# A change to a kernel

A Trainium2 kernel in Tile. Each change is traced through the code before it is run; then its result is given, and at the end why.

## The inputs

From the reference program:

~~~python
D_MODEL = 1024
BATCH = 1
SEQ = 1024
DEPTH = 1
CHUNK = 64
N_MEM = 256
N_MIXERS = 3
MIXER_W = D_MODEL
GDN_DK = 128
GDN_DV = 128
GDN_HEADS = MIXER_W // GDN_DV
GDN_KW = GDN_HEADS * GDN_DK
GDN_VW = GDN_HEADS * GDN_DV
GDN_QKV = 2 * GDN_KW + GDN_VW
CONV_K = 4
ML_DQK = 64
ML_DV = 128
ML_HEADS = MIXER_W // ML_DV
ML_KW = ML_HEADS * ML_DQK
ML_VW = ML_HEADS * ML_DV
SB_DH = 64
SB_HEADS = MIXER_W // SB_DH
SB_W = SB_HEADS * SB_DH
SB_BLOCK = 128
MEM_HEADS = 4
MEM_DH = 128
MEM_W = MEM_HEADS * MEM_DH
MIX_W = MIXER_W + MEM_W
GDN_IN = GDN_QKV + GDN_VW + 2 * GDN_HEADS + MEM_W
ML_IN = 2 * ML_KW + 2 * ML_VW + 2 * ML_HEADS + MEM_W
SB_IN = 3 * SB_W + MEM_W
D_FF = -(-8 * D_MODEL // (3 * 256)) * 256
N_GDN = (DEPTH + 2) // N_MIXERS
N_ML = (DEPTH + 1) // N_MIXERS
N_SB = DEPTH // N_MIXERS
EPS = 1e-6
kernel_name = "hybrid_gdn_mlstm_stickbreak_mem_trunk"
_drawn_inputs = setup_inputs
def setup_inputs(seed: int = 0) -> dict:
    key = jax.random.key(seed)
    ks = jax.random.split(key, 24)
    dt = jnp.exp(jax.random.uniform(ks[14], (N_GDN, GDN_HEADS), jnp.float32,
                                    minval=math.log(1e-3), maxval=math.log(1e-1)))
    return {
        "x": jax.random.normal(ks[0], (BATCH, SEQ, D_MODEL), jnp.float32),
        "mem": jax.random.normal(ks[1], (BATCH, N_MEM, D_MODEL), jnp.float32),
        "mem_norm": _gain(ks[2], (D_MODEL,)),
        "norm_pre_mix": _gain(ks[3], (DEPTH, D_MODEL)),
        "norm_post_mix": _gain(ks[4], (DEPTH, D_MODEL)),
        "norm_pre_ffn": _gain(ks[5], (DEPTH, D_MODEL)),
        "norm_post_ffn": _gain(ks[6], (DEPTH, D_MODEL)),
        "w_mem_kv": _w(ks[7], (DEPTH, D_MODEL, 2 * MEM_W), D_MODEL),
        "w_out": _w(ks[8], (DEPTH, MIX_W, D_MODEL), MIX_W),
        "w_ffn_in": _w(ks[9], (DEPTH, D_MODEL, 2 * D_FF), D_MODEL),
        "w_ffn_out": _w(ks[10], (DEPTH, D_FF, D_MODEL), D_FF),
        "gdn_w_in": _w(ks[11], (N_GDN, D_MODEL, GDN_IN), D_MODEL),
        "gdn_conv": _w(ks[12], (N_GDN, CONV_K, GDN_QKV), CONV_K),
        "gdn_a_log": jnp.log(jax.random.uniform(ks[13], (N_GDN, GDN_HEADS), jnp.float32, minval=1.0, maxval=16.0)),
        "gdn_dt_bias": dt + jnp.log(-jnp.expm1(-dt)),
        "gdn_out_norm": _gain(ks[15], (N_GDN, GDN_DV)),
        "ml_w_in": _w(ks[16], (N_ML, D_MODEL, ML_IN), D_MODEL),
        "ml_i_bias": 0.1 * jax.random.normal(ks[17], (N_ML, ML_HEADS), jnp.float32),
        "ml_f_bias": jax.random.uniform(ks[18], (N_ML, ML_HEADS), jnp.float32, minval=3.0, maxval=6.0),
        "ml_out_norm": _gain(ks[19], (N_ML, ML_DV)),
        "sb_w_in": _w(ks[20], (N_SB, D_MODEL, SB_IN), D_MODEL),
    }
def setup_inputs(seed=0):
    import zlib
    import numpy as np
    out = dict(_drawn_inputs(seed))
    spreads = {}
    factors = {'mem_norm': 8.0,
     'norm_post_mix': 3.5,
     'norm_pre_ffn': 3.261,
     'norm_post_ffn': 16.415,
     'gdn_out_norm': 20.37}
    for name, (base, spread) in spreads.items():
        noise = np.random.default_rng([zlib.crc32(name.encode()), seed]).standard_normal(out[name].shape)
        drawn = base * np.exp(spread * noise) if base else spread * noise
        out[name] = __import__('jax').numpy.asarray(drawn.astype(out[name].dtype))
    for name, factor in factors.items():
        out[name] = (out[name] * factor).astype(out[name].dtype)
    return out
~~~

## The kernel

This version passes the check below. Parts that the changes do not touch are left out, as marked.

~~~python
from contextlib import ExitStack
import numpy as np
import concourse.bass as bass
import concourse.tile as tile
from concourse import mybir
from concourse._compat import with_exitstack
F32 = mybir.dt.float32
F32R = mybir.dt.float32r
F16 = mybir.dt.float16
AF = mybir.ActivationFunctionType
ALU = mybir.AluOpType
AX = mybir.AxisListType
P = 128
S = 1024
D = 1024
NT = S // P
ND = D // P
H = 8
MH = 4
NM = 256
DFF = 2816
NF = DFF // P
HF = 512
EPS = 1e-6
# ... lines 25 to 37 stand in the diff
    y_d = [dram.tile([P, S], F32, name=f"y_d{i}") for i in range(H + MH)]
    km_d = [dram.tile([P, NM], F32, name=f"km_d{i}") for i in range(MH)]
    vm_d = [dram.tile([P, HF], F32, name=f"vm_d{i}") for i in range(2)]
    h_d = [dram.tile([P, D], F32, name=f"h_d{i}") for i in range(NT)]
    def load_const(src, shape, dt, name):
        t = const.tile(shape, dt, name=name)
        nc.sync.dma_start(t, src)
        return t
    ident = load_const(a["ident"], [P, P], F32, "ident_sb")
    gcol = load_const(a["gcols"], [P, 3, ND], F32, "gcols_sb")
# ... lines 48 to 50 left out
    def rstd_into(dst, ss, scale, w):
        t = small.tile([P, 8], F32, tag="rs", name="rs", bufs=3)
        nc.gpsimd.tensor_scalar(out=t[:, :w], in0=ss, scalar1=scale, scalar2=EPS,
                                op0=ALU.mult, op1=ALU.add)
        nc.gpsimd.tensor_tensor(out=dst, in0=t[:, :w], in1=mhalf[:, :w], op=ALU.pow)
    small = ctx.enter_context(tc.tile_pool(name="small", bufs=2))
    def split(raw, shape, hitag, lotag, hb=None, lb=None, lo_eng=None):
# ... lines 58 to 62 left out
    def load_split(src, shape=(P, ND, P), zero_cols=None):
# ... lines 64 to 74 left out
    for _ in range(2):
# ... lines 76 to 79 left out
    def next_w(idx=[0]):
        while len(wq) < min(idx[0] + 1 + AHEAD, len(specs)):
            kind, src = specs[len(wq)]
            wq.append(load_split(src, shape={"v": (P, 2, HF), "r": (P, D)}.get(kind, (P, ND, P)),
                                 zero_cols=16 if kind == "ab" else None))
        idx[0] += 1
        return wq[idx[0] - 1]
    def mm3(ps, whi, wlo, uhi, ulo, first, last):
        nc.tensor.matmul(ps, whi, uhi, start=first, stop=False)
        nc.tensor.matmul(ps, whi, ulo, start=False, stop=False)
        nc.tensor.matmul(ps, wlo, uhi, start=False, stop=last)
    s1 = ExitStack()
# ... lines 92 to 100 stand in the diff
        for dt in range(ND):
            pt = gbank("pt")
            for n in range(nt):
                nc.tensor.transpose(pt[:, n * P:(n + 1) * P], xn[n][:, dt * P:(dt + 1) * P], ident)
            g = gcol[:, gi, dt:dt + 1]
            w = nt * P
            nc.scalar.activation(hi_of(dt), pt[:, :w], AF.Copy, scale=g)
            nc.vector.scalar_tensor_tensor(out=lo_of(dt), in0=pt[:, :w], scalar=g,
                                           in1=hi_of(dt).bitcast(F32),
# ... lines 110 to 118 stand in the diff
        xs = []
        for n in range(4):
            t = xp.tile([P, D], F32, tag="xin", name="xin", bufs=8)
            nc.sync.dma_start(t, a["x"][(hf * 4 + n) * P:(hf * 4 + n + 1) * P, :])
            rms_rows(t, t)
            xs.append(t)
        norm_transpose(xs, 0, lambda dt: uhi[hf][:, dt, :], lambda dt: ulo[hf][:, dt, :], 4)
    tri = load_const(a["tri"], [P, P], F32, "tri_sb")
    ident16 = load_const(a["ident16"], [P, P], F16, "ident16_sb")
    lvmask = load_const(a["lvmask"], [P, len(LEVELS), 64], F16, "lvmask_sb")
    mu = load_const(a["mu"], [P, P], F16, "mu_sb")
    convw = load_const(a["convw"], [P, 24, 4], F32, "convw_sb")
    onorm = load_const(a["onorm"], [P, 1], F32, "onorm_sb")
    alog = load_const(a["alog"].broadcast_to([P, H]), [P, H], F32, "alog_sb")
    dtb = load_const(a["dtb"].broadcast_to([P, H]), [P, H], F32, "dtb_sb")
    ones = const.tile([P, P], F32, name="ones_sb")
# ... lines 135 to 149 stand in the diff
    ab = xp.tile([P, 16, NT], F32, tag="abt", name="abt", bufs=1)
    nc.vector.tensor_copy(ab, pab[:, :16 * NT].rearrange("p (n c) -> p c n", c=16))
    a_in = ab[:, 0:H, :]
    b_in = ab[:, H:2 * H, :]
    shp = [P, H, NT]
    def ct(name):
        return const.tile(shp, F32, name=name)
    def tmp(name):
        return xp.tile(shp, F32, tag=name, name=name, bufs=1)
    beta, neg_eg, eg_last, eg_tot, gc = ct("beta"), ct("neg_eg"), ct("eg_last"), ct("eg_tot"), ct("gc")
    t1 = tmp("t1")
    nc.scalar.activation(t1, b_in, AF.Exp, scale=-1.0)
# ... lines 162 to 184 left out
    pg = gbank("pg")
# ... lines 186 to 201 left out
    mp = xp
# ... lines 203 to 211 left out
    for hm in range(MH):
        whi, wlo = next_w()
        pk = gbank("pkm")
# ... lines 215 to 220 left out
    for d2 in range(ND // 2):
        whi, wlo = next_w()
        for k in range(2):
            dt = d2 * 2 + k
            for m in range(2):
                mh_ = mhi[:, dt, m * P:(m + 1) * P]
                ml_ = mlo[:, dt, m * P:(m + 1) * P]
                nc.tensor.matmul(pvm[m], mh_, whi[:, k, :], start=(dt == 0), stop=False)
                nc.tensor.matmul(pvm[m], mh_, wlo[:, k, :], start=False, stop=False)
                nc.tensor.matmul(pvm[m], ml_, whi[:, k, :], start=False, stop=(dt == ND - 1))
    for m in range(2):
        vm = mp.tile([P, HF], F32, tag="vm", name="vm")
        nc.vector.tensor_copy(vm, pvm[m])
        nc.sync.dma_start(vm_d[m], vm)
    s0.close()
# ... lines 236 to 255 stand in the diff
        for j in (2, 1, 0):
            nc.vector.scalar_tensor_tensor(out=cf, in0=cb[:, 1 + j:1 + j + S], scalar=w[:, j:j + 1],
                                           in1=cf, op0=ALU.mult, op1=ALU.add)
# ... lines 259 to 515 stand in the diff
        nc.sync.dma_start(t, a["grows"][i:i + 1, :].broadcast_to([P, D]))
        grow.append(t)
    uhi = [bp.tile([P, ND, HF], F32R, name=f"u2hi{i}") for i in range(2)]
    ulo = [bp.tile([P, ND, HF], F32R, name=f"u2lo{i}") for i in range(2)]
# ... lines 520 to 533 stand in the diff
            for n in range(4):
                ts_ = slice(n * P, (n + 1) * P)
                for d in range(2):
                    ds_ = slice(d * HF, (d + 1) * HF)
                    o = acc[n][d]
# ... lines 539 to 589 stand in the diff
            wh = fp.tile([P, D], F32R, tag="woh", name="woh", bufs=3)
            wl = fp.tile([P, D], F32R, tag="wol", name="wol", bufs=3)
            nc.scalar.copy(wh, raw)
            nc.gpsimd.tensor_tensor(out=wl, in0=raw, in1=wh.bitcast(F32), op=ALU.subtract)
            wos[k] = (wh, wl)
        last = gi == len(GROUPS) - 1
        for n in range(NT):
            ts_ = slice(n * P, (n + 1) * P)
            acc = [gbank(f"fo{d}") for d in range(2)]
            for k in range(k0, k1):
                for d in range(2):
                    ds_ = slice(d * HF, (d + 1) * HF)
                    gh, gl = gts[k]
                    wh, wl = wos[k]
                    nc.tensor.matmul(acc[d], gh[:, ts_], wh[:, ds_], start=(k == k0), stop=False)
                    nc.tensor.matmul(acc[d], gh[:, ts_], wl[:, ds_], start=False, stop=False)
                    nc.tensor.matmul(acc[d], gl[:, ts_], wh[:, ds_], start=False, stop=(k == k1 - 1))
            for d in range(2):
                ds_ = slice(d * HF, (d + 1) * HF)
                if gi == 0:
                    nc.vector.tensor_copy(facc[n][:, ds_], acc[d])
                else:
                    nc.vector.tensor_tensor(out=facc[n][:, ds_], in0=acc[d], in1=facc[n][:, ds_], op=ALU.add)
            if last:
# ... lines 614 to 622 stand in the diff
                nc.vector.tensor_tensor(out=hr, in0=facc[n], in1=hr, op=ALU.add)
                nc.sync.dma_start(out[n * P:(n + 1) * P, :], hr)
def _layout(inp):
    g = {k: np.asarray(inp[k]) for k in
         ("x", "mem", "mem_norm", "norm_pre_mix", "norm_post_mix", "norm_pre_ffn", "norm_post_ffn",
# ... lines 628 to 630 left out
    def tiles(w):
        k, n = w.shape
# ... lines 633 to 640 left out
    mu = np.eye(P, dtype=np.float16)
# ... lines 642 to 682 left out
~~~

## The check

Each version is built for the chip and then run in the instruction-level simulator with its race detector on. The run must end, and the outputs must be finite and agree with the reference within bounds. A version can fail by a data race, a semaphore race, a deadlock, NaN or inf, wrong values, a read of memory that it has not written, or a refusal by the build. The simulator fills memory that was never written with NaN and refuses most reads of bytes that still belong to an earlier tile. Tile gives a tile its slot at its first write; tiles of one tag take their slots in the order in which the code first writes them, while other ready work may be reordered; a deadlock over slots is found when the kernel is built.

## Change 1, to the kernel above

~~~diff
--- before.py
+++ after.py
@@ -25,13 +25,14 @@
 MEM_SCALE = 128 ** -0.5
 LEVELS = (2, 4, 8, 16, 32, 64)
 AHEAD = 2
-KORD = list(range(H, H + MH)) + list(range(H))
+KORD = list(range(H + MH))
 GROUPS = ((0, 2), (2, 4), (4, 7), (7, 10), (10, 13), (13, 16), (16, 19), (19, 22))
 @with_exitstack
 def trunk_kernel(ctx: ExitStack, tc: tile.TileContext, a: dict, out: bass.AP):
     nc = tc.nc
     PS = bass.MemoryType.PSUM
     const = ctx.enter_context(tc.tile_pool(name="const", bufs=1))
+    ps = ctx.enter_context(tc.tile_pool(name="ps", bufs=1, space=PS))
     wp = ctx.enter_context(tc.tile_pool(name="wp", bufs=2))
     dram = ctx.enter_context(tc.tile_pool(name="dram", bufs=1, space=bass.MemoryType.DRAM))
     grow_d = dram.tile([H * NT, P], F32, name="grow_d")
@@ -92,9 +93,10 @@
     up = s1.enter_context(tc.tile_pool(name="up", bufs=1))
     uhi = [up.tile([P, ND, HF], F32R, name=f"uhi{i}") for i in range(2)]
     ulo = [up.tile([P, ND, HF], F32R, name=f"ulo{i}") for i in range(2)]
-    ps1 = s1.enter_context(tc.tile_pool(name="ps1", bufs=2, space=PS))
     def gbank(name):
-        return ps1.tile([P, HF], F32, tag="g", name=name, bufs=4)
+        return ps.tile([P, HF], F32, tag="g", name=name, bufs=6)
+    def pbank(name):
+        return ps.tile([P, HF], F32, tag="pj", name=name, bufs=2)
     s0 = ExitStack()
     xp = s0.enter_context(tc.tile_pool(name="xp", bufs=2, side="right"))
     def norm_transpose(xn, gi, hi_of, lo_of, nt):
@@ -110,9 +112,9 @@
                                            op0=ALU.mult, op1=ALU.subtract)
     def rms_rows(src_tile, xn):
         junk = xp.tile([P, D], F32, tag="xj", name="xj")
-        ss = small.tile([P, 1], F32, tag="ss", name="ss", bufs=4)
+        ss = small.tile([P, 1], F32, tag="ss", name="ss", bufs=6)
         nc.scalar.activation(junk, src_tile, AF.Square, accum_out=ss)
-        rs = small.tile([P, 1], F32, tag="rstd", name="rstd", bufs=4)
+        rs = small.tile([P, 1], F32, tag="rstd", name="rstd", bufs=6)
         rstd_into(rs, ss, 1.0 / D, 1)
         nc.vector.tensor_scalar(out=xn, in0=src_tile, scalar1=rs, scalar2=None, op0=ALU.mult)
     for hf in range(2):
@@ -135,15 +137,15 @@
     nc.gpsimd.memset(ones, 1.0)
     def proj():
         whi, wlo = next_w()
-        ps = ps1.tile([P, S], F32, tag="pj", name="pj")
         for hf in range(2):
+            pj = pbank("pj")
             for dt in range(ND):
-                mm3(ps[:, hf * HF:(hf + 1) * HF], whi[:, dt, :], wlo[:, dt, :],
-                    uhi[hf][:, dt, :], ulo[hf][:, dt, :], dt == 0, dt == ND - 1)
-        return ps
-    ps_ab = proj()
+                mm3(pj, whi[:, dt, :], wlo[:, dt, :], uhi[hf][:, dt, :], ulo[hf][:, dt, :],
+                    dt == 0, dt == ND - 1)
+            yield hf, pj
     ab_c = xp.tile([16, S], F32, tag="abc", name="abc", bufs=1)
-    nc.scalar.copy(ab_c, ps_ab[:16, :])
+    for hf, pj in proj():
+        nc.scalar.copy(ab_c[:, hf * HF:(hf + 1) * HF], pj[:16, :])
     pab = gbank("pab")
     for n in range(NT):
         nc.tensor.transpose(pab[:, n * 16:(n + 1) * 16], ab_c[:, n * P:(n + 1) * P], ident[:16, :16])
@@ -236,20 +238,26 @@
     hp = s1.enter_context(tc.tile_pool(name="hp", bufs=1, side="right", reuse_waits="tile"))
     s1p = ExitStack()
     pp = s1p.enter_context(tc.tile_pool(name="pp", bufs=2, side="right", reuse_waits="tile"))
+    C4 = 4
     zt = []
     for i, b in enumerate(LEVELS):
-        z = hp.tile([P, S], F16, name=f"zlev{i}")
+        z = hp.tile([P, C4, P], F16, name=f"zlev{i}")
         nc.gpsimd.memset(z, 0.0)
         zt.append(z)
-    def u4(pool, tag, dt=F32, bufs=None, name=None):
-        return pool.tile([P, NT, P], dt, tag=tag, name=name or tag, bufs=bufs)
+    def u4(tag, bufs, dt=F32, name=None):
+        return hp.tile([P, C4, P], dt, tag=tag, name=name or tag, bufs=bufs)
     def flat(t):
         return t.rearrange("p n c -> p (n c)")
-    def conv_silu(ps, ct_i):
+    def b3(t):
+        return t.rearrange("p (n c) -> p n c", c=P)
+    def bc(col):
+        return col.unsqueeze(2).broadcast_to([P, C4, P])
+    def conv_silu(ct_i):
         cb = pp.tile([P, S + 4], F32, tag="cb", name="cb")
         nc.gpsimd.memset(cb[:, 0:4], 0.0)
-        nc.scalar.copy(cb[:, 4:], ps)
-        cv = u4(pp, "cv", bufs=4)
+        for hf, pj in proj():
+            nc.scalar.copy(cb[:, 4 + hf * HF:4 + (hf + 1) * HF], pj)
+        cv = pp.tile([P, NT, P], F32, tag="cv", name="cv", bufs=4)
         cf = flat(cv)
         w = convw[:, ct_i, :]
         nc.vector.tensor_scalar(out=cf, in0=cb[:, 4:], scalar1=w[:, 3:4], scalar2=None, op0=ALU.mult)
@@ -259,257 +267,261 @@
         nc.scalar.activation(cf, cf, AF.Silu)
         return cv
     def transposes(src, name):
-        res = []
-        for hf in range(2):
-            pt = gbank(name)
-            for n in range(4):
-                nc.tensor.transpose(pt[:, n * P:(n + 1) * P], src[:, hf * 4 + n, :], ident)
-            res.append(pt)
-        return res
-    def b3(t):
-        return t.rearrange("p (n c) -> p n c", c=P)
-    def bc(col, n0, n1):
-        return col[:, n0:n1].unsqueeze(2).broadcast_to([P, n1 - n0, P])
-    def stats(pts):
-        sq = u4(hp, "sq")
-        for hf in range(2):
-            nc.scalar.activation(flat(sq)[:, hf * HF:(hf + 1) * HF], pts[hf], AF.Square)
-        ss = small.tile([P, NT], F32, tag="ss8", name="ss8", bufs=3)
-        nc.vector.tensor_reduce(out=ss, in_=sq, axis=AX.X, op=ALU.add)
+        pt = gbank(name)
+        for n in range(C4):
+            nc.tensor.transpose(pt[:, n * P:(n + 1) * P], src[:, n, :], ident)
+        return pt
+    def sumsq(pt):
+        ss = small.tile([P, C4], F32, tag="ss8", name="ss8", bufs=4)
+        junk = u4("sq", 2, name="junk")
+        for n in range(C4):
+            nc.scalar.activation(junk[:, n, :], pt[:, n * P:(n + 1) * P], AF.Square, accum_out=ss[:, n:n + 1])
         return ss
-    def head(h):
-        kT = conv_silu(proj(), 8 + h)
-        pk = transposes(kT, "pk")
-        rk = small.tile([P, NT], F32, tag="rk", name="rk")
-        rstd_into(rk, stats(pk), 1.0, NT)
-        kh = u4(hp, "kh")
-        for hf in range(2):
-            nc.vector.tensor_tensor(out=kh[:, hf * 4:hf * 4 + 4, :], in0=b3(pk[hf]),
-                                    in1=bc(rk, hf * 4, hf * 4 + 4), op=ALU.mult)
-        khT = u4(hp, "khT")
+    def p_k(h, st):
+        st["kT"] = conv_silu(8 + h)
+    def p_vq(h, st):
+        st["vT"] = conv_silu(16 + h)
+        st["qT"] = conv_silu(h)
+    def p_z(h, st):
+        zs = pp.tile([P, S], F32, tag="zs", name="zs")
+        for hf, pj in proj():
+            nc.scalar.activation(zs[:, hf * HF:(hf + 1) * HF], pj, AF.Silu)
+        st["zs"] = zs
+    def k_chain(h, hf, hd, st):
+        n0 = hf * C4
+        pk = transposes(hd["kT"][:, n0:n0 + C4, :], "pk")
+        rk = small.tile([P, C4], F32, tag="rk", name="rk")
+        rstd_into(rk, sumsq(pk), 1.0, C4)
+        kh = u4("kh", 1)
+        nc.vector.tensor_tensor(out=kh, in0=b3(pk), in1=bc(rk), op=ALU.mult)
+        khT = u4("khT", 3)
         pkt = transposes(kh, "pkt")
-        for hf in range(2):
-            nc.scalar.copy(flat(khT)[:, hf * HF:(hf + 1) * HF], pkt[hf])
-        kg = u4(hp, "kg")
-        nc.gpsimd.tensor_tensor(out=kg, in0=kh, in1=bc(eg_last[:, h, :], 0, NT), op=ALU.mult)
-        gr = u4(hp, "gr")
-        nc.sync.dma_start(flat(gr), grow_d[h * NT:(h + 1) * NT, :].rearrange("n i -> (n i)").unsqueeze(0).broadcast_to([P, S]))
-        E = u4(hp, "E")
-        nc.gpsimd.tensor_tensor(out=E, in0=gr, in1=bc(gc[:, h, :], 0, NT), op=ALU.subtract)
-        nc.gpsimd.affine_select(out=E, in_=E, pattern=[[0, NT], [1, P]], compare_op=ALU.is_ge,
+        nc.scalar.copy(flat(khT), pkt)
+        kg = u4("kg", 3)
+        nc.gpsimd.tensor_tensor(out=kg, in0=kh, in1=bc(eg_last[:, h, n0:n0 + C4]), op=ALU.mult)
+        gr = u4("gr", 3)
+        nc.sync.dma_start(flat(gr), grow_d[h * NT + n0:h * NT + n0 + C4, :].rearrange("n i -> (n i)")
+                          .unsqueeze(0).broadcast_to([P, HF]))
+        E = u4("E", 3)
+        nc.gpsimd.tensor_tensor(out=E, in0=gr, in1=bc(gc[:, h, n0:n0 + C4]), op=ALU.subtract)
+        nc.gpsimd.affine_select(out=E, in_=E, pattern=[[0, C4], [1, P]], compare_op=ALU.is_ge,
                                 fill=-30000.0, base=0, channel_multiplier=-1)
         nc.scalar.activation(flat(E), flat(E), AF.Exp)
         nc.scalar.activation(flat(gr), flat(gr), AF.Exp)
-        at = u4(hp, "sq", name="at")
-        for hf in range(2):
-            pkk = gbank("pkk")
-            for n in range(4):
-                m = hf * 4 + n
-                nc.tensor.matmul(pkk[:, n * P:(n + 1) * P], khT[:, m, :], khT[:, m, :], start=True, stop=True)
-            for n in range(4):
-                m = hf * 4 + n
-                nc.vector.scalar_tensor_tensor(out=at[:, m, :], in0=pkk[:, n * P:(n + 1) * P],
-                                               scalar=beta[:, h, m:m + 1], in1=E[:, m, :],
-                                               op0=ALU.mult, op1=ALU.mult)
-        nc.gpsimd.affine_select(out=at, in_=at, pattern=[[0, NT], [1, P]], compare_op=ALU.not_equal,
+        at = u4("sq", 2, name="at")
+        pkk = gbank("pkk")
+        for n in range(C4):
+            nc.tensor.matmul(pkk[:, n * P:(n + 1) * P], khT[:, n, :], khT[:, n, :], start=True, stop=True)
+        for n in range(C4):
+            nc.vector.scalar_tensor_tensor(out=at[:, n, :], in0=pkk[:, n * P:(n + 1) * P],
+                                           scalar=beta[:, h, n0 + n:n0 + n + 1], in1=E[:, n, :],
+                                           op0=ALU.mult, op1=ALU.mult)
+        nc.gpsimd.affine_select(out=at, in_=at, pattern=[[0, C4], [1, P]], compare_op=ALU.not_equal,
                                 fill=1.0, base=0, channel_multiplier=-1)
-        ah = u4(hp, "ah", F16)
-        al = u4(hp, "al", F16)
+        ah = u4("ah", 2, F16)
+        al = u4("al", 2, F16)
         nc.scalar.copy(flat(ah), flat(at))
-        nc.vector.tensor_tensor(out=flat(al), in0=flat(at), in1=flat(ah), op=ALU.subtract)
-        U = u4(hp, "U", F16)
-        T = u4(hp, "T", F16)
-        nc.vector.tensor_tensor(out=U, in0=ah, in1=mu.unsqueeze(1).broadcast_to([P, NT, P]), op=ALU.mult)
+        nc.gpsimd.tensor_tensor(out=flat(al), in0=flat(at), in1=flat(ah), op=ALU.subtract)
+        st.update(khT=khT, kg=kg, gr=gr, E=E, ah=ah, al=al)
+    def inverse(h, hf, hd, st):
+        ah, al = st["ah"], st["al"]
+        U = u4("U", 2, F16)
+        T = u4("T", 2, F16)
+        nc.vector.tensor_tensor(out=U, in0=ah, in1=mu.unsqueeze(1).broadcast_to([P, C4, P]), op=ALU.mult)
         ptt = gbank("ptt").bitcast(F16)
-        for n in range(NT):
+        for n in range(C4):
             nc.tensor.transpose(ptt[:, n * P:(n + 1) * P], U[:, n, :], ident16)
-        nc.scalar.copy(flat(T), ptt)
+        nc.scalar.copy(flat(T), ptt[:, :HF])
         for i, b in enumerate(LEVELS):
-            def even(t, n=None):
-                if n is None:
-                    return flat(t).rearrange("p (m two b) -> p m two b", two=2, b=b)[:, :, 0, :]
-                return t[:, n, :].rearrange("p (m two b) -> p m two b", two=2, b=b)[:, :, 0, :]
-            def odd(t, n=None):
-                if n is None:
-                    return flat(t).rearrange("p (m two b) -> p m two b", two=2, b=b)[:, :, 1, :]
-                return t[:, n, :].rearrange("p (m two b) -> p m two b", two=2, b=b)[:, :, 1, :]
-            Z = zt[i].rearrange("p (n c) -> p n c", c=P)
+            def half(t, k):
+                v = flat(t) if len(t.shape) == 3 else t
+                return v.rearrange("p (m two b) -> p m two b", two=2, b=b)[:, :, k, :]
+            Z = zt[i]
             pz = gbank("pz")
-            for n in range(NT):
-                nc.tensor.matmul(pz[:, n * 64:(n + 1) * 64], ah[:, n, :], even(T, n), start=True, stop=True)
+            for n in range(C4):
+                nc.tensor.matmul(pz[:, n * 64:(n + 1) * 64], ah[:, n, :], half(T[:, n, :], 0), start=True, stop=True)
             nc.vector.tensor_tensor(
                 out=Z.rearrange("p n (m two b) -> p n m two b", two=2, b=b)[:, :, :, 0, :],
-                in0=pz.rearrange("p (n m b) -> p n m b", n=NT, b=b),
-                in1=lvmask[:, i, :].rearrange("p (m b) -> p m b", b=b).unsqueeze(1).broadcast_to([P, NT, 64 // b, b]),
+                in0=pz[:, :C4 * 64].rearrange("p (n m b) -> p n m b", n=C4, b=b),
+                in1=lvmask[:, i, :].rearrange("p (m b) -> p m b", b=b).unsqueeze(1)
+                .broadcast_to([P, C4, 64 // b, b]),
                 op=ALU.mult)
             pT = gbank("pT")
-            for n in range(NT):
-                nc.tensor.matmul(pT[:, n * 64:(n + 1) * 64], U[:, n, :], even(Z, n), start=True, stop=True)
+            for n in range(C4):
+                nc.tensor.matmul(pT[:, n * 64:(n + 1) * 64], U[:, n, :], half(Z[:, n, :], 0), start=True, stop=True)
             pU = gbank("pU")
-            for n in range(NT):
-                nc.tensor.matmul(pU[:, n * 64:(n + 1) * 64], Z[:, n, :], odd(U, n), start=True, stop=True)
-            nc.vector.tensor_tensor(out=even(T), in0=pT.rearrange("p (m b) -> p m b", b=b), in1=even(T), op=ALU.add)
-            nc.vector.tensor_tensor(out=odd(U), in0=pU.rearrange("p (m b) -> p m b", b=b), in1=odd(U), op=ALU.add)
-        e16 = u4(hp, "e16", F16)
-        for hf in range(2):
-            pe = gbank("pe")
-            for n in range(4):
-                m = hf * 4 + n
-                nc.tensor.matmul(pe[:, n * P:(n + 1) * P], ah[:, m, :], T[:, m, :], start=True, stop=False)
-                nc.tensor.matmul(pe[:, n * P:(n + 1) * P], al[:, m, :], T[:, m, :], start=False, stop=True)
-            nc.vector.tensor_tensor(out=e16[:, hf * 4:hf * 4 + 4, :],
-                                    in0=ident.unsqueeze(1).broadcast_to([P, 4, P]), in1=b3(pe), op=ALU.subtract)
-        v1 = u4(hp, "v1", F16)
-        for hf in range(2):
-            pv = gbank("pv")
-            for n in range(4):
-                m = hf * 4 + n
-                nc.tensor.matmul(pv[:, n * P:(n + 1) * P], e16[:, m, :], U[:, m, :], start=True, stop=True)
-            nc.vector.tensor_tensor(out=v1[:, hf * 4:hf * 4 + 4, :], in0=b3(pv), in1=U[:, hf * 4:hf * 4 + 4, :], op=ALU.add)
-        uf = u4(hp, "uf")
-        for hf in range(2):
-            pv = gbank("pv2")
-            for n in range(4):
-                m = hf * 4 + n
-                nc.tensor.matmul(pv[:, n * P:(n + 1) * P], e16[:, m, :], v1[:, m, :], start=True, stop=True)
-            nc.vector.tensor_tensor(out=uf[:, hf * 4:hf * 4 + 4, :], in0=b3(pv), in1=U[:, hf * 4:hf * 4 + 4, :], op=ALU.add)
-        vT = conv_silu(proj(), 16 + h)
-        pvt = transposes(vT, "pvt")
-        vt = u4(hp, "vt")
-        for hf in range(2):
-            nc.scalar.copy(flat(vt)[:, hf * HF:(hf + 1) * HF], pvt[hf])
-        qT = conv_silu(proj(), h)
+            for n in range(C4):
+                nc.tensor.matmul(pU[:, n * 64:(n + 1) * 64], Z[:, n, :], half(U[:, n, :], 1), start=True, stop=True)
+            nc.vector.tensor_tensor(out=half(T, 0), in0=pT[:, :C4 * 64].rearrange("p (m b) -> p m b", b=b),
+                                    in1=half(T, 0), op=ALU.add)
+            nc.vector.tensor_tensor(out=half(U, 1), in0=pU[:, :C4 * 64].rearrange("p (m b) -> p m b", b=b),
+                                    in1=half(U, 1), op=ALU.add)
+        e16 = u4("e16", 1, F16)
+        pe = gbank("pe")
+        for n in range(C4):
+            nc.tensor.matmul(pe[:, n * P:(n + 1) * P], ah[:, n, :], T[:, n, :], start=True, stop=False)
+            nc.tensor.matmul(pe[:, n * P:(n + 1) * P], al[:, n, :], T[:, n, :], start=False, stop=True)
+        nc.vector.tensor_tensor(out=e16, in0=ident.unsqueeze(1).broadcast_to([P, C4, P]), in1=b3(pe), op=ALU.subtract)
+        v1 = u4("v1", 1, F16)
+        pv = gbank("pv")
+        for n in range(C4):
+            nc.tensor.matmul(pv[:, n * P:(n + 1) * P], e16[:, n, :], U[:, n, :], start=True, stop=True)
+        nc.vector.tensor_tensor(out=v1, in0=b3(pv), in1=U, op=ALU.add)
+        uf = u4("uf", 2)
+        pv = gbank("pv2")
+        for n in range(C4):
+            nc.tensor.matmul(pv[:, n * P:(n + 1) * P], e16[:, n, :], v1[:, n, :], start=True, stop=True)
+        nc.vector.tensor_tensor(out=uf, in0=b3(pv), in1=U, op=ALU.add)
+        st["uf"] = uf
+    def vq(h, hf, hd, st):
+        n0 = hf * C4
+        pvt = transposes(hd["vT"][:, n0:n0 + C4, :], "pvt")
+        vt = u4("vt", 2)
+        nc.scalar.copy(flat(vt), pvt)
+        qT = hd["qT"][:, n0:n0 + C4, :]
         pq = transposes(qT, "pq")
-        rq = small.tile([P, NT], F32, tag="rq", name="rq")
-        rstd_into(rq, stats(pq), 1.0, NT)
-        for hf in range(2):
-            pqk = gbank("pqk")
-            for n in range(4):
-                m = hf * 4 + n
-                nc.tensor.matmul(pqk[:, n * P:(n + 1) * P], khT[:, m, :], qT[:, m, :], start=True, stop=True)
-            nc.vector.tensor_tensor(out=E[:, hf * 4:hf * 4 + 4, :], in0=b3(pqk), in1=E[:, hf * 4:hf * 4 + 4, :], op=ALU.mult)
-        nc.vector.tensor_tensor(out=flat(gr), in0=flat(qT), in1=flat(gr), op=ALU.mult)
-        pz_ = proj()
-        zs = u4(pp, "zs")
-        nc.scalar.activation(flat(zs), pz_, AF.Silu)
-        st = None
-        os_ = u4(hp, "os")
-        osq = u4(hp, "sq", name="osq")
-        po = None
-        for n in range(NT):
-            if n % 4 == 0:
-                po = gbank("po")
+        rq = small.tile([P, C4], F32, tag="rq", name="rq", bufs=4)
+        rstd_into(rq, sumsq(pq), 1.0, C4)
+        khT, E, gr = st["khT"], st["E"], st["gr"]
+        pqk = gbank("pqk")
+        for n in range(C4):
+            nc.tensor.matmul(pqk[:, n * P:(n + 1) * P], khT[:, n, :], qT[:, n, :], start=True, stop=True)
+        nc.vector.tensor_tensor(out=E, in0=b3(pqk), in1=E, op=ALU.mult)
+        nc.gpsimd.tensor_tensor(out=gr, in0=qT, in1=gr, op=ALU.mult)
+        st.update(vt=vt, rq=rq)
+    def scan(h, hf, hd, st):
+        khT, E, gr, kg, uf, vt = (st[k] for k in ("khT", "E", "gr", "kg", "uf", "vt"))
+        po = gbank("po")
+        for c in range(C4):
+            n = hf * C4 + c
+            S0 = hd.get("S")
             pc = gbank("pc")
             if n == 0:
                 r = vt[:, 0, :]
             else:
-                nc.tensor.matmul(pc[:, 0:P], khT[:, n, :], st, start=True, stop=True)
-                rt = small.tile([P, P], F32, tag="r", name="r")
-                nc.vector.scalar_tensor_tensor(out=rt, in0=pc[:, 0:P], scalar=neg_eg[:, h, n:n + 1],
-                                               in1=vt[:, n, :], op0=ALU.mult, op1=ALU.add)
-                r = rt
-            nc.tensor.matmul(pc[:, P:2 * P], uf[:, n, :], r, start=True, stop=True)
+                nc.tensor.matmul(pc[:, 0:P], khT[:, c, :], S0, start=True, stop=True)
+                r = small.tile([P, P], F32, tag="r", name="r")
+                nc.vector.scalar_tensor_tensor(out=r, in0=pc[:, 0:P], scalar=neg_eg[:, h, n:n + 1],
+                                               in1=vt[:, c, :], op0=ALU.mult, op1=ALU.add)
+            nc.tensor.matmul(pc[:, P:2 * P], uf[:, c, :], r, start=True, stop=True)
             vn = small.tile([P, P], F32, tag="vn", name="vn")
             nc.vector.tensor_scalar(out=vn, in0=pc[:, P:2 * P], scalar1=beta[:, h, n:n + 1],
                                     scalar2=None, op0=ALU.mult)
             if n < NT - 1:
-                nc.tensor.matmul(pc[:, 2 * P:3 * P], kg[:, n, :], vn, start=True, stop=True)
+                nc.tensor.matmul(pc[:, 2 * P:3 * P], kg[:, c, :], vn, start=True, stop=True)
                 sn = small.tile([P, P], F32, tag="st", name="st", bufs=3)
                 if n == 0:
                     nc.vector.tensor_copy(sn, pc[:, 2 * P:3 * P])
                 else:
-                    nc.vector.scalar_tensor_tensor(out=sn, in0=st, scalar=eg_tot[:, h, n:n + 1],
+                    nc.vector.scalar_tensor_tensor(out=sn, in0=S0, scalar=eg_tot[:, h, n:n + 1],
                                                    in1=pc[:, 2 * P:3 * P], op0=ALU.mult, op1=ALU.add)
-            o = po[:, (n % 4) * P:(n % 4 + 1) * P]
+                hd["S"] = sn
+            o = po[:, c * P:(c + 1) * P]
             if n > 0:
-                nc.tensor.matmul(o, gr[:, n, :], st, start=True, stop=False)
-            nc.tensor.matmul(o, E[:, n, :], vn, start=(n == 0), stop=True)
-            if n < NT - 1:
-                st = sn
-            if n % 4 == 3:
-                hf = n // 4
-                nc.scalar.copy(flat(os_)[:, hf * HF:(hf + 1) * HF], po)
-                nc.scalar.activation(flat(osq)[:, hf * HF:(hf + 1) * HF], po, AF.Square)
-        oss = small.tile([P, NT], F32, tag="ss8", name="oss", bufs=3)
-        nc.vector.tensor_reduce(out=oss, in_=osq, axis=AX.X, op=ALU.add)
-        rq2 = small.tile([P, NT], F32, tag="rq2", name="rq2")
+                nc.tensor.matmul(o, gr[:, c, :], S0, start=True, stop=False)
+            nc.tensor.matmul(o, E[:, c, :], vn, start=(n == 0), stop=True)
+        os_ = u4("os", 2)
+        nc.scalar.copy(flat(os_), po)
+        st["oss"] = sumsq(po)
+        st["os"] = os_
+    def post(h, hf, hd, st):
+        rq, oss, os_ = st["rq"], st["oss"], st["os"]
+        rq2 = small.tile([P, C4], F32, tag="rq2", name="rq2")
         nc.gpsimd.tensor_tensor(out=rq2, in0=rq, in1=rq, op=ALU.mult)
         nc.gpsimd.tensor_tensor(out=rq2, in0=rq2, in1=oss, op=ALU.mult)
-        sc = small.tile([P, NT], F32, tag="sc", name="sc")
-        rstd_into(sc, rq2, 1.0 / (128.0 * 128.0), NT)
+        sc = small.tile([P, C4], F32, tag="sc", name="sc")
+        rstd_into(sc, rq2, 1.0 / (128.0 * 128.0), C4)
         nc.gpsimd.tensor_tensor(out=sc, in0=sc, in1=rq, op=ALU.mult)
         nc.gpsimd.tensor_scalar(out=sc, in0=sc, scalar1=128.0 ** -0.5, scalar2=1.0, op0=ALU.mult, op1=ALU.mult)
-        nc.vector.tensor_tensor(out=os_, in0=os_, in1=bc(sc, 0, NT), op=ALU.mult)
+        nc.gpsimd.tensor_tensor(out=os_, in0=os_, in1=bc(sc), op=ALU.mult)
         pyt = transposes(os_, "pyt")
-        yt = flat(zs)
-        for hf in range(2):
-            nc.vector.scalar_tensor_tensor(out=yt[:, hf * HF:(hf + 1) * HF], in0=pyt[hf], scalar=onorm,
-                                           in1=yt[:, hf * HF:(hf + 1) * HF], op0=ALU.mult, op1=ALU.mult)
-        nc.sync.dma_start(y_d[h], yt)
-    for h in range(H):
-        head(h)
+        y = hd["zs"][:, hf * HF:(hf + 1) * HF]
+        nc.vector.scalar_tensor_tensor(out=y, in0=pyt, scalar=onorm, in1=y, op0=ALU.mult, op1=ALU.mult)
+        nc.sync.dma_start(y_d[h][:, hf * HF:(hf + 1) * HF], y)
+    hd = [{} for _ in range(H)]
+    st = [{} for _ in range(2 * H)]
+    def stage(fn, u):
+        if 0 <= u < 2 * H:
+            fn(u // 2, u % 2, hd[u // 2], st[u])
+    p_k(0, hd[0])
+    for i in range(2 * H + 4):
+        stage(scan, i - 2)
+        stage(post, i - 3)
+        stage(inverse, i - 1)
+        if i % 2 == 0 and i // 2 < H:
+            p_vq(i // 2, hd[i // 2])
+        stage(vq, i - 1)
+        stage(k_chain, i)
+        if i % 2 == 1 and i // 2 < H:
+            p_z(i // 2, hd[i // 2])
+            if i // 2 + 1 < H:
+                p_k(i // 2 + 1, hd[i // 2 + 1])
     s1p.close()
     s1m = ExitStack()
     mp = s1m.enter_context(tc.tile_pool(name="mp", bufs=1, side="right", reuse_waits="tile"))
-    for hm in range(MH):
-        pq = proj()
-        kvr = mp.tile([P, 2 * NM], F32, tag="kvr", name="kvr", bufs=2)
+    def mem_q(hm):
+        kvr = mp.tile([P, 2 * NM], F32, tag="kvr", name="kvr")
         nc.sync.dma_start(kvr[:, :NM], km_d[hm])
         for m in range(2):
             nc.sync.dma_start(kvr[:, NM + m * P:NM + (m + 1) * P], vm_d[m][:, hm * P:(hm + 1) * P])
-        kvh = mp.tile([P, 2 * NM], F32R, tag="kvh", name="kvh", bufs=2)
-        kvl = mp.tile([P, 2 * NM], F32R, tag="kvl", name="kvl", bufs=2)
+        kvh = mp.tile([P, 2 * NM], F32R, tag="kvh", name="kvh")
+        kvl = mp.tile([P, 2 * NM], F32R, tag="kvl", name="kvl")
         nc.scalar.copy(kvh, kvr)
         nc.vector.tensor_tensor(out=kvl, in0=kvr, in1=kvh.bitcast(F32), op=ALU.subtract)
-        qh = mp.tile([P, S], F32R, tag="qh", name="qh")
-        ql = mp.tile([P, S], F32R, tag="ql", name="ql")
-        nc.scalar.copy(qh, pq)
-        nc.vector.tensor_tensor(out=ql, in0=pq, in1=qh.bitcast(F32), op=ALU.subtract)
-        for hf in range(2):
-            pth = mp.tile([P, 2, HF], F32R, tag="pth", name="pth")
-            ptl = mp.tile([P, 2, HF], F32R, tag="ptl", name="ptl")
-            ptp = [gbank(f"ptp{m}") for m in range(2)]
-            for n2 in range(2):
-                psc = gbank("psc")
-                for j in range(2):
-                    t0 = (hf * 4 + n2 * 2 + j) * P
-                    o = psc[:, j * NM:(j + 1) * NM]
-                    nc.tensor.matmul(o, qh[:, t0:t0 + P], kvh[:, :NM], start=True, stop=False)
-                    nc.tensor.matmul(o, qh[:, t0:t0 + P], kvl[:, :NM], start=False, stop=False)
-                    nc.tensor.matmul(o, ql[:, t0:t0 + P], kvh[:, :NM], start=False, stop=True)
-                mx2 = small.tile([P, 2], F32, tag="mx2", name="mx2")
-                nc.vector.tensor_reduce(out=mx2, in_=psc.rearrange("p (j m) -> p j m", j=2), axis=AX.X, op=ALU.max)
-                nb = small.tile([P, 2], F32, tag="nb", name="nb")
-                nc.vector.tensor_scalar(out=nb, in0=mx2, scalar1=-MEM_SCALE, scalar2=None, op0=ALU.mult)
-                pr = mp.tile([P, 2, NM], F32, tag="pr", name="pr", bufs=2)
-                sm = small.tile([P, 2], F32, tag="sm", name="sm")
-                for j in range(2):
-                    nc.scalar.activation(pr[:, j, :], psc[:, j * NM:(j + 1) * NM], AF.Exp,
-                                         bias=nb[:, j:j + 1], scale=MEM_SCALE, accum_out=sm[:, j:j + 1])
-                rc = small.tile([P, 2], F32, tag="rc", name="rc")
-                nc.vector.reciprocal(rc, sm)
-                for j in range(2):
-                    nc.vector.tensor_scalar(out=pr[:, j, :], in0=pr[:, j, :], scalar1=rc[:, j:j + 1],
-                                            scalar2=None, op0=ALU.mult)
-                    for m in range(2):
-                        n = n2 * 2 + j
-                        nc.tensor.transpose(ptp[m][:, n * P:(n + 1) * P], pr[:, j, m * P:(m + 1) * P], ident)
-            for m in range(2):
-                nc.scalar.copy(pth[:, m, :], ptp[m])
-                nc.vector.tensor_tensor(out=ptl[:, m, :], in0=ptp[m], in1=pth[:, m, :].bitcast(F32), op=ALU.subtract)
-            py = gbank("pym")
-            for m in range(2):
-                c0 = NM + m * P
-                mm3(py, kvh[:, c0:c0 + P], kvl[:, c0:c0 + P], pth[:, m, :], ptl[:, m, :], m == 0, m == 1)
-            ym = mp.tile([P, HF], F32, tag="ym", name="ym", bufs=1)
-            nc.vector.tensor_copy(ym, py)
-            nc.sync.dma_start(y_d[H + hm][:, hf * HF:(hf + 1) * HF], ym)
+        for hf, pj in proj():
+            qh = mp.tile([P, HF], F32R, tag="qh", name="qh", bufs=2)
+            ql = mp.tile([P, HF], F32R, tag="ql", name="ql", bufs=2)
+            nc.scalar.copy(qh, pj)
+            nc.vector.tensor_tensor(out=ql, in0=pj, in1=qh.bitcast(F32), op=ALU.subtract)
+            yield hm, hf, qh, ql, kvh, kvl
+    def mem_attn(hm, hf, qh, ql, kvh, kvl):
+        pth = mp.tile([P, 2, HF], F32R, tag="pth", name="pth", bufs=2)
+        ptl = mp.tile([P, 2, HF], F32R, tag="ptl", name="ptl", bufs=2)
+        for n2 in range(2):
+            psc = gbank("psc")
+            for j in range(2):
+                t0 = (n2 * 2 + j) * P
+                o = psc[:, j * NM:(j + 1) * NM]
+                nc.tensor.matmul(o, qh[:, t0:t0 + P], kvh[:, :NM], start=True, stop=False)
+                nc.tensor.matmul(o, qh[:, t0:t0 + P], kvl[:, :NM], start=False, stop=False)
+                nc.tensor.matmul(o, ql[:, t0:t0 + P], kvh[:, :NM], start=False, stop=True)
+            mx2 = small.tile([P, 2], F32, tag="mx2", name="mx2")
+            nc.vector.tensor_reduce(out=mx2, in_=psc.rearrange("p (j m) -> p j m", j=2), axis=AX.X, op=ALU.max)
+            nb = small.tile([P, 2], F32, tag="nb", name="nb")
+            nc.vector.tensor_scalar(out=nb, in0=mx2, scalar1=-MEM_SCALE, scalar2=None, op0=ALU.mult)
+            pr = mp.tile([P, 2, NM], F32, tag="pr", name="pr", bufs=2)
+            sm = small.tile([P, 2], F32, tag="sm", name="sm")
+            for j in range(2):
+                nc.scalar.activation(pr[:, j, :], psc[:, j * NM:(j + 1) * NM], AF.Exp,
+                                     bias=nb[:, j:j + 1], scale=MEM_SCALE, accum_out=sm[:, j:j + 1])
+            rc = small.tile([P, 2], F32, tag="rc", name="rc")
+            nc.vector.reciprocal(rc, sm)
+            ptp = gbank("ptp").rearrange("p (m n c) -> p m n c", m=2, n=2)
+            for j in range(2):
+                nc.vector.tensor_scalar(out=pr[:, j, :], in0=pr[:, j, :], scalar1=rc[:, j:j + 1],
+                                        scalar2=None, op0=ALU.mult)
+                for m in range(2):
+                    nc.tensor.transpose(ptp[:, m, j, :], pr[:, j, m * P:(m + 1) * P], ident)
+            ts_ = slice(n2 * 2 * P, (n2 + 1) * 2 * P)
+            nc.scalar.copy(pth[:, :, ts_], ptp.rearrange("p m n c -> p m (n c)"))
+            nc.vector.tensor_tensor(out=ptl[:, :, ts_], in0=ptp.rearrange("p m n c -> p m (n c)"),
+                                    in1=pth[:, :, ts_].bitcast(F32), op=ALU.subtract)
+        return hm, hf, kvh, kvl, pth, ptl
+    def mem_pv(hm, hf, kvh, kvl, pth, ptl):
+        py = gbank("pym")
+        for m in range(2):
+            c0 = NM + m * P
+            mm3(py, kvh[:, c0:c0 + P], kvl[:, c0:c0 + P], pth[:, m, :], ptl[:, m, :], m == 0, m == 1)
+        ym = mp.tile([P, HF], F32, tag="pr", name="ym", bufs=2)
+        nc.vector.tensor_copy(ym, py)
+        nc.sync.dma_start(y_d[H + hm][:, hf * HF:(hf + 1) * HF], ym)
+    for hm in range(MH):
+        for args in mem_q(hm):
+            mem_pv(*mem_attn(*args))
     s1m.close()
     s1.close()
     bp = ctx.enter_context(tc.tile_pool(name="bp", bufs=1, reuse_waits="tile"))
-    ps2 = ctx.enter_context(tc.tile_pool(name="ps2", bufs=8, space=PS, reuse_waits="tile"))
-    def gbank(name):
-        return ps2.tile([P, HF], F32, tag="b", name=name)
+    gp = ctx.enter_context(tc.tile_pool(name="gp", bufs=2, reuse_waits="tile"))
     grow = []
     for i in range(2):
         t = const.tile([P, D], F32, name=f"grow{i}")
@@ -520,14 +532,13 @@
     s2 = ExitStack()
     yp = s2.enter_context(tc.tile_pool(name="yp", bufs=2, side="right", reuse_waits="tile"))
     xp = yp
-    hts = []
-    for hf in range(2):
-        acc = [[gbank(f"acc{n}_{d}") for d in range(2)] for n in range(4)]
+    def out_proj(hf):
+        acc = [[(pbank if n == 0 else gbank)(f"acc{n}_{d}") for d in range(2)] for n in range(4)]
         for ki, k in enumerate(KORD):
-            yr = yp.tile([P, HF], F32, tag="yr", name="yr", bufs=4)
+            yr = yp.tile([P, HF], F32, tag="yr", name="yr", bufs=3)
             nc.sync.dma_start(yr, y_d[k][:, hf * HF:(hf + 1) * HF])
-            yh = yp.tile([P, HF], F32R, tag="yh", name="yh", bufs=4)
-            yl = yp.tile([P, HF], F32R, tag="yl", name="yl", bufs=4)
+            yh = yp.tile([P, HF], F32R, tag="yh", name="yh", bufs=3)
+            yl = yp.tile([P, HF], F32R, tag="yl", name="yl", bufs=3)
             nc.scalar.copy(yh, yr)
             nc.vector.tensor_tensor(out=yl, in0=yr, in1=yh.bitcast(F32), op=ALU.subtract)
             whi, wlo = next_w()
@@ -539,51 +550,75 @@
                     nc.tensor.matmul(o, yh[:, ts_], whi[:, ds_], start=(ki == 0), stop=False)
                     nc.tensor.matmul(o, yh[:, ts_], wlo[:, ds_], start=False, stop=False)
                     nc.tensor.matmul(o, yl[:, ts_], whi[:, ds_], start=False, stop=(ki == len(KORD) - 1))
+        return acc
+    def rstd1(ss):
+        rs = small.tile([P, 1], F32, tag="rstd", name="rstd", bufs=6)
+        rstd_into(rs, ss, 1.0 / D, 1)
+        return rs
+    def post_mix(hf, acc):
         xs = []
         for n in range(4):
             tn = hf * 4 + n
-            xr = yp.tile([P, D], F32, tag="xr", name="xr")
+            ht = yp.tile([P, D], F32, tag="ht", name="ht", bufs=2)
+            xr = yp.tile([P, D], F32, tag="xr", name="xr", bufs=2)
             nc.sync.dma_start(xr, a["x"][tn * P:(tn + 1) * P, :])
-            yo = yp.tile([P, D], F32, tag="yo", name="yo", bufs=3)
+            ss2 = small.tile([P, 2], F32, tag="ss2", name="ss2", bufs=4)
             for d in range(2):
-                nc.vector.tensor_copy(yo[:, d * HF:(d + 1) * HF], acc[n][d])
-            ht = yp.tile([P, D], F32, tag="ht", name="ht", bufs=5)
-            ss = small.tile([P, 1], F32, tag="ss", name="ss", bufs=4)
-            nc.scalar.activation(ht, yo, AF.Square, accum_out=ss)
-            rs = small.tile([P, 1], F32, tag="rstd", name="rstd", bufs=4)
-            rstd_into(rs, ss, 1.0 / D, 1)
-            nc.vector.scalar_tensor_tensor(out=yo, in0=yo, scalar=rs, in1=grow[0], op0=ALU.mult, op1=ALU.mult)
-            nc.gpsimd.tensor_tensor(out=ht, in0=yo, in1=xr, op=ALU.add)
+                nc.scalar.activation(ht[:, d * HF:(d + 1) * HF], acc[n][d], AF.Square, accum_out=ss2[:, d:d + 1])
+            ss = small.tile([P, 1], F32, tag="ss", name="ss", bufs=6)
+            nc.gpsimd.tensor_tensor(out=ss, in0=ss2[:, 0:1], in1=ss2[:, 1:2], op=ALU.add)
+            rs = rstd1(ss)
+            for d in range(2):
+                ds_ = slice(d * HF, (d + 1) * HF)
+                nc.vector.scalar_tensor_tensor(out=ht[:, ds_], in0=acc[n][d], scalar=rs, in1=grow[0][:, ds_],
+                                               op0=ALU.mult, op1=ALU.mult)
+            nc.vector.tensor_tensor(out=ht, in0=ht, in1=xr, op=ALU.add)
             nc.sync.dma_start(h_d[tn], ht)
-            hn = yp.tile([P, D], F32, tag="hn", name="hn", bufs=5)
-            rms_rows(ht, hn)
+            ss = small.tile([P, 1], F32, tag="ss", name="ss", bufs=6)
+            hn = yp.tile([P, D], F32, tag="hn", name="hn", bufs=8)
+            nc.scalar.activation(hn, ht, AF.Square, accum_out=ss)
+            rs = rstd1(ss)
+            nc.scalar.activation(hn, ht, AF.Copy, scale=rs)
             xs.append(hn)
+        return xs
+    def to_u2(hf, xs):
         norm_transpose(xs, 2, lambda dt: uhi[hf][:, dt, :], lambda dt: ulo[hf][:, dt, :], 4)
+    xs0 = post_mix(0, out_proj(0))
+    acc1 = out_proj(1)
+    to_u2(0, xs0)
+    xs1 = post_mix(1, acc1)
+    gts, ws = {}, {}
+    def ffn_in(k, hf):
+        if k not in ws:
+            ws[k] = (next_w(), next_w())
+            gts[k] = (gp.tile([P, S], F32R, tag="gh", name="gh", bufs=3),
+                      gp.tile([P, S], F32R, tag="gl", name="gl", bufs=3))
+        gh, gl = gts[k]
+        pg = (pbank, gbank)[hf]("pg_")
+        pu = (pbank, gbank)[hf]("pu_")
+        for pp_, w in zip((pg, pu), ws[k]):
+            for dt in range(ND):
+                mm3(pp_, w[0][:, dt, :], w[1][:, dt, :], uhi[hf][:, dt, :], ulo[hf][:, dt, :],
+                    dt == 0, dt == ND - 1)
+        sg = gp.tile([P, HF], F32, tag="sg", name="sg")
+        nc.scalar.activation(sg, pg, AF.Silu)
+        nc.vector.tensor_tensor(out=sg, in0=pu, in1=sg, op=ALU.mult)
+        hs = slice(hf * HF, (hf + 1) * HF)
+        nc.scalar.copy(gh[:, hs], sg)
+        nc.vector.tensor_tensor(out=gl[:, hs], in0=sg, in1=gh[:, hs].bitcast(F32), op=ALU.subtract)
+    ffn_in(0, 0)
+    ffn_in(1, 0)
+    to_u2(1, xs1)
     s2.close()
+    done = {(0, 0), (1, 0)}
     fp = ctx.enter_context(tc.tile_pool(name="fp", bufs=2, side="right", reuse_waits="tile"))
-    xp = fp
     facc = [fp.tile([P, D], F32, name=f"facc{n}", bufs=1) for n in range(NT)]
     for gi, (k0, k1) in enumerate(GROUPS):
-        gts, wos = {}, {}
+        wos = {}
         for k in range(k0, k1):
-            wg = next_w()
-            wu = next_w()
-            gh = fp.tile([P, S], F32R, tag="gh", name="gh", bufs=3)
-            gl = fp.tile([P, S], F32R, tag="gl", name="gl", bufs=3)
             for hf in range(2):
-                pg = gbank("pg_")
-                pu = gbank("pu_")
-                for ps, w in ((pg, wg), (pu, wu)):
-                    for dt in range(ND):
-                        mm3(ps, w[0][:, dt, :], w[1][:, dt, :], uhi[hf][:, dt, :], ulo[hf][:, dt, :],
-                            dt == 0, dt == ND - 1)
-                sg = fp.tile([P, HF], F32, tag="sg", name="sg")
-                nc.scalar.activation(sg, pg, AF.Silu)
-                nc.vector.tensor_tensor(out=sg, in0=pu, in1=sg, op=ALU.mult)
-                hs = slice(hf * HF, (hf + 1) * HF)
-                nc.scalar.copy(gh[:, hs], sg)
-                nc.vector.tensor_tensor(out=gl[:, hs], in0=sg, in1=gh[:, hs].bitcast(F32), op=ALU.subtract)
-            gts[k] = (gh, gl)
+                if (k, hf) not in done:
+                    ffn_in(k, hf)
         for k in range(k0, k1):
             raw = wp.tile([P, D], F32, tag="raw", name="raw")
             nc.sync.dma_start(raw, a["w_ffn_out"][k * P:(k + 1) * P, :])
@@ -614,9 +649,9 @@
                 hr = fp.tile([P, D], F32, tag="hr", name="hr")
                 nc.sync.dma_start(hr, h_d[n])
                 sq = fp.tile([P, D], mybir.dt.bfloat16, tag="fsq", name="fsq", bufs=1)
-                ss = small.tile([P, 1], F32, tag="ss", name="ss", bufs=4)
+                ss = small.tile([P, 1], F32, tag="ss", name="ss", bufs=6)
                 nc.scalar.activation(sq, facc[n], AF.Square, accum_out=ss)
-                rs = small.tile([P, 1], F32, tag="rstd", name="rstd", bufs=4)
+                rs = small.tile([P, 1], F32, tag="rstd", name="rstd", bufs=6)
                 rstd_into(rs, ss, 1.0 / D, 1)
                 nc.vector.scalar_tensor_tensor(out=facc[n], in0=facc[n], scalar=rs, in1=grow[1],
                                                op0=ALU.mult, op1=ALU.mult)
~~~

### Trace

1. Diff in order.
   - `KORD` becomes 0..11.
   - PSUM pool `ps` replaces `ps1` and `ps2`. `gbank` is tag "g" with 6 slots and `pbank` is tag "pj" with 2, one bank each.
   - "ss" and "rstd" go to 6.
   - `proj` becomes a generator of halves.
   - `hp` tiles become [P,4,P], with several slots for many tags.
   - `head` is split into `p_k`, `p_vq`, `p_z`, `k_chain`, `inverse`, `vq`, `scan` and `post`, run skewed over 16 units.
   - Memory attention runs per half; `ym` takes tag "pr".
   - Pool `gp` is new. `post_mix` reads PSUM directly. `to_u2` is delayed, and `ffn_in(0,0)` and `ffn_in(1,0)` are moved ahead.

2. PSUM. 6+2 = 8 banks of 2 KiB, exactly the space. `for ps, w in` is now `for pp_, w`, so the outer `ps` is not rebound in printed lines. `pvm` is made in left-out lines.

3. Weight order. Old: per head k, v, q, z. New: `p_k(0)`; i=0 v,q; i=1 z0 then k1; i=2 v1,q1; i=3 z1,k2; i=15 z7 and no k. The sequence is the same. Memory takes one `next_w` per `hm`; the FFN takes two per k in ascending k. The row specs that must follow `KORD` are in left-out lines. The changed constant is shared, and `y_d[k]` follows it.

4. Tag "cv", 4 slots. Writes go kT0, vT0, qT0, kT1, vT1, qT1. At i=2 `p_vq(1)` is traced before `vq(1)`, which still reads `hd["vT"]` and `hd["qT"]` of head 0. vT1 takes kT0's slot, since `k_chain(1)` ended at i=1. qT1 finds vT0, qT0, kT1 and vT1 all live. Is that a deadlock? vT0 is released by the `pvt` transposes. These need a "g" bank (`p_vq` takes none), vT0 itself, and nothing from qT1. `vt` has 2 slots, and vt(0) and vt(1) fit. Blocked qT1 holds one "cb"; its "pj" halves are already copied out. Ready work may overtake, so `vq(1)` runs and frees vT0. i=4 to i=14 repeat this; there is no cycle.

5. Skewed lifetimes.
   - khT, kg, gr, E: born at i=u, last read by `scan` at u+2, ahead of `k_chain(u+2)`. Two are needed, three given.
   - ah, al: read at u+1 before the next birth.
   - uf, vt: born at u+1, read at u+2 before the next.
   - os: os(u+1) is born before `post(u)`; two slots.
   - "ss8": oss(u), then vq(u+1), k(u+2) and oss(u+1) precede `post(u)`. That is exactly four.
   - rq: vq(u) to `post(u)` at u+3, at most two live of four.
   - zs(h) is born at 2h+1, last read at 2h+4; zs(h+2) is born at 2h+5. Two suffice.
   - "sq": junk and `at` are short-lived.

6. Scan. u=0: n=0 has `S0` None, `r = vt[:,0,:]`, and `sn` is stored. c=3 stores S for n=3, and u=1 c=0 reads it for n=4. n=7 stores none. In `po`, `gr` starts and `E` with start=False closes. The start of c+1 needs sn(c), hence vn(c). E(c) is traced earlier into the same bank of the same tile, where two TensorE instructions keep queue order, so the bit clearing of a start, which the Trainium skill's PSUM page gives for the whole bank, meets completed groups. This is the same bank pattern and trace order as before.

7. Indices. `grow_d[h*NT+n0 : +4]` gives 512 values; `eg_last`, `gc` and `beta` use n0. `half(T,0)` is [P,256/b,b] against `pT[:, :256]`: equal. `ptt` is [P,1024] F16, with 512 written and 512 copied. Z's odd halves stay zero from the memset. `sumsq` fills all four columns before `rstd_into` with w=4, under `t[:, :w]`.

8. Engines. `al`, `gr` and `os_` products move to gpsimd, all operands in SBUF. `al` mixes F32 and F16 inputs; the skill's GPSIMD page computes ordinary elementwise in fp32, so the residual keeps its value. No gpsimd operand is a PSUM tile: `ss2` is SBUF.

9. Memory attention. Each `ptp` bank splits to m=2, n=2, c=128; all four blocks are transposed before the copy into `pth[:, :, ts_]`, ts_ 0:256 then 256:512. `t0` is 0..384 inside a half-wide `qh`. `ym` and `pr` are both 2048 bytes. kvh(hm+1) waits for `mem_pv(hm,1)`, traced earlier. `y_d[H+hm]` gets both halves.

10. Output projection. acc takes 2 pj and 6 g. `acc1` holds all eight when `to_u2(0)`, which needs "g", is traced ahead of `post_mix(1)`. Is this a cycle? `post_mix(1)` takes ht, xr, ss, ss2, rs and hn, and no "g". hn needs 4+4 = 8 slots, given 8. So it reads acc1, frees banks, and `pt` proceeds. `ht` is overwritten only after Square on both halves; its final values precede the DMA and `hn`.

11. FFN early calls. `ws[0]` and `ws[1]` hold four weight pairs. The slot count is in left-out lines, so fewer than four is tried. With three, wu1 waits for wg0, released by the matmuls of `ffn_in(0,1)`. Those need "g" banks and `to_u2(1)`, neither depending on wu1. `sg(0,1)` must follow `sg(1,0)`, whose first write needs only pg with wg1. With two, the `ffn_in(0,1)` matmuls still run without `sg`. No cycle appears. `done` skips exactly the two finished halves, so gh and gl are fully written before `gh[:, ts_]` is read.

12. Space.
    - Before, FFN `fp`: 32+12+12+4+12+12+8+2 = 94 KiB.
    - Now, `yp`+`gp`: 18+8+8+32+28 = 94 KiB. `fp`+`gp` is also 94 KiB.
    - `small` grows by 11 slots of 32 bytes, 352 bytes.
    - const is about 12,896 bytes with `mhalf`; small 4,896; bp 65,536; phase 96,256. The sum is about 179,600 of about 212,800, leaving about 33,200 for `wp`.
    - `wp` is hidden: raw 8,192 plus three hi and three lo at 4,096 each gives 32,768, which fits by about 450. Two pairs fit easily; four would not have fitted before.
    - Head phase: `hp` falls from 60 to 58 KiB.

13. Pool order. `yp` and `fp` are on the right, `bp` and `gp` on the left, opened after `s1.close()`. `ffn_in` before `s2.close()` uses `gp`, `wp`, `bp` and PSUM, not `yp`. `to_u2` uses `gbank`, not `xp`, and `rms_rows` is no longer called after the `xp = yp` line.

14. Weighing. No printed fault is found. The riskiest new access is qT1's write in "cv" while head 0's vT and qT await `vq(1)`. It closes because `pvt = transposes(hd["vT"]...)` depends on nothing of qT1. What remains is a slot cycle in hidden weight slots or the thin space margin. The forecast is that the build finishes and the values agree.

Verdict before the run: it passes the check (chance of passing: 82 in 100).

### Result

The version passed the check.

## Why change 1 passed

A near version was refused by the build:

~~~text
AssertionError: In a pool, same tags must have the same bufs, align_bytes and offset, but bufs 6 != 4 or align_bytes 32 != 32 or offset None != None for ss
  line 715, in kernel: nc = build(arrays)
  line 710, in build: trunk_kernel(tc, aps, out)
  line 586, in trunk_kernel: xs0 = post_mix(0, out_proj(0))
  line 568, in post_mix: ss = small.tile([P, 1], F32, tag="ss", name="ss", bufs=6)
~~~

From that version to this one:

~~~diff
--- before.py
+++ after.py
@@ -113,7 +113,7 @@
     def rms_rows(src_tile, xn):
         junk = xp.tile([P, D], F32, tag="xj", name="xj")
-        ss = small.tile([P, 1], F32, tag="ss", name="ss", bufs=4)
+        ss = small.tile([P, 1], F32, tag="ss", name="ss", bufs=6)
         nc.scalar.activation(junk, src_tile, AF.Square, accum_out=ss)
-        rs = small.tile([P, 1], F32, tag="rstd", name="rstd", bufs=4)
+        rs = small.tile([P, 1], F32, tag="rstd", name="rstd", bufs=6)
         rstd_into(rs, ss, 1.0 / D, 1)
         nc.vector.tensor_scalar(out=xn, in0=src_tile, scalar1=rs, scalar2=None, op0=ALU.mult)
@@ -650,7 +650,7 @@
                 nc.sync.dma_start(hr, h_d[n])
                 sq = fp.tile([P, D], mybir.dt.bfloat16, tag="fsq", name="fsq", bufs=1)
-                ss = small.tile([P, 1], F32, tag="ss", name="ss", bufs=4)
+                ss = small.tile([P, 1], F32, tag="ss", name="ss", bufs=6)
                 nc.scalar.activation(sq, facc[n], AF.Square, accum_out=ss)
-                rs = small.tile([P, 1], F32, tag="rstd", name="rstd", bufs=4)
+                rs = small.tile([P, 1], F32, tag="rstd", name="rstd", bufs=6)
                 rstd_into(rs, ss, 1.0 / D, 1)
                 nc.vector.scalar_tensor_tensor(out=facc[n], in0=facc[n], scalar=rs, in1=grow[1],
~~~

The whole kernel shares one `small` pool, and the tags "ss" and "rstd" are requested in three regions: `rms_rows`, `post_mix` with `rstd1`, and the final FFN block. The message states the rule: within a pool, the same tag must have the same bufs, align_bytes and offset. This version writes `bufs=6` in every printed request for both tags, so the requests agree.

The near version kept `bufs=4` in `rms_rows`, which runs first and fixes "ss" at 4. The call in `post_mix`, `ss = small.tile([P, 1], F32, tag="ss", name="ss", bufs=6)`, then met "bufs 6 != 4 ... for ss", and the build stopped. "rstd" had the same mismatch, but the build never reached it. The final block's `bufs=4` would likely be refused too if only `rms_rows` were corrected (not run).

The slot-sharing risks hold as well. qT1 waits for the slot of vT0, which `pvt = transposes(hd["vT"][:, n0:n0 + C4, :], "pvt")` frees without needing qT1. `hn` has 8 slots for the 4+4 tiles, so `post_mix(1)` can empty `acc1` before `to_u2(0)` gets its banks. The pass bears both out for the build and simulator; nothing was run on a chip.

The trace in hindsight. The slot-order work in steps 4, 5 and 10 carried the forecast. 

Recounted: `small` has 11 more slots, 352 bytes; `hp` goes from 60 to 58 KiB; the FFN phase is 94 KiB; the sum is about 179,600, leaving about 33,200.

The gap is elsewhere: step 1 records that "ss" and "rstd" go to 6, yet no step compares bufs across every request for one tag. Step 9 gives `ym` and `pr` equal bytes without noting that both say `bufs=2`. That rule is what refused the near version.

Steps 2, 3, 11 and 12 rested partly on left-out lines: `pvm`, the weight order, and the weight slots. The pass settles that the build found no slot cycle and had enough space; the actual weight slot count stays unseen.

To carry over. When a change alters `bufs` for a tag in a pool shared across phases, list every `tile()` request for that tag in that pool, including those in phases the change otherwise leaves alone, and check that they all give the same value.
